# A change to a kernel

A Trainium2 kernel in raw Bass. Each change is traced through the code before it is run; then its result is given, and at the end why.

## The inputs

From the reference program:

~~~python
D_MODEL = 1024
BATCH = 1
SEQ = 512
DEPTH = 2
GRID_W = 64
ROPE_THETA = 500000.0
Q_BLOCK = 128
A_HEADS = 4
A_HEAD_DIM = 64
A_ROT = A_HEAD_DIM // 4
A_Q = A_HEADS * 2 * A_HEAD_DIM
A_K = A_HEADS * 2 * A_HEAD_DIM
A_V = A_HEADS * 2 * A_HEAD_DIM
B_HEADS = 8
B_NOPE = 64
B_ROPE = 32
B_V = 64
B_Q_RANK = 256
B_KV_RANK = 128
C_HEADS = 16
C_HEAD_DIM = 64
C_WIDTH = C_HEADS * C_HEAD_DIM
NA_ROWS = 8
NA_COLS = 16
N_GROUPS = 4
EXPERTS_PER_GROUP = 8
N_EXPERTS = N_GROUPS * EXPERTS_PER_GROUP
TOP_K = 2
D_EXPERT = 512
MOE_BLOCK = 128
DN_ALPHA = (2 * DEPTH) ** 0.25
DN_BETA = (8 * DEPTH) ** -0.25
LN_EPS = 1e-5
RMS_EPS = 1e-6
EVEN_IN = A_Q + A_K + A_V + B_Q_RANK + B_KV_RANK + B_ROPE
EVEN_SPLITS = (A_Q, A_Q + A_K, A_Q + A_K + A_V, A_Q + A_K + A_V + B_Q_RANK,
               A_Q + A_K + A_V + B_Q_RANK + B_KV_RANK)
EVEN_OUT = A_HEADS * 2 * A_HEAD_DIM + B_HEADS * B_V
N_EVEN = (DEPTH + 1) // 2
N_ODD = DEPTH // 2
RET_HEADS = 4
RET_DK = 128
RET_DV = 128
def setup_inputs(seed=0):
    out = dict(first_inputs(seed))
    for name, value in second_inputs(seed + 1).items():
        if name != "x":
            out[name + "_2"] = value
    return out
def setup_inputs(seed=0):
    import zlib
    import numpy as np
    out = dict(_drawn_inputs(seed))
    spreads = {}
    factors = {'even_lam_k2': 3.022,
     'even_subln_g': 4.19,
     'even_q_norm_g': 8.0,
     'even_kv_norm_g': 6.708,
     'odd_rel_bias': 8.0,
     'b_router_group': 7.7,
     'b_router_expert': 4.487,
     'norm_ffn_2': 3.04,
     'gdn_out_gain_2': 6.839,
     'lru_b_a_2': 200.0,
     'lru_b_x_2': 64.0,
     'ffn_conv_b_2': 5.498,
     'norm_final_2': 25.707,
     'lru_conv_b_2': 8.0,
     'lru_w_a_2': 3.055}
    for name, (base, spread) in spreads.items():
        noise = np.random.default_rng([zlib.crc32(name.encode()), seed]).standard_normal(out[name].shape)
        drawn = base * np.exp(spread * noise) if base else spread * noise
        out[name] = __import__('jax').numpy.asarray(drawn.astype(out[name].dtype))
    for name, factor in factors.items():
        out[name] = (out[name] * factor).astype(out[name].dtype)
    return out
~~~

## The kernel

This version passes the check below. Parts that the changes do not touch are left out, as marked.

~~~python
from contextlib import ExitStack
import math
import concourse.bass as bass
from concourse import mybir
ALU = mybir.AluOpType
ACT = mybir.ActivationFunctionType
F32 = mybir.dt.float32
F32R = mybir.dt.float32r
U32 = mybir.dt.uint32
I32 = mybir.dt.int32
AX_X = mybir.AxisListType.X
P = 128
D = 1024
S = 512
T = S // P
KD = D // P
BANK = 512
# ... lines 18 to 20 left out
B_HEADS, B_NOPE, B_ROPE, B_V = 8, 64, 32, 64
B_QK = B_NOPE + B_ROPE
B_Q_RANK, B_KV_RANK = 256, 128
EVEN_IN = 3 * A_QKV + B_Q_RANK + B_KV_RANK + B_ROPE
# ... lines 25 to 51 left out
        full = np.zeros((P, a.shape[1]), np.float32)
# ... lines 53 to 100 left out
        self.bank, self.n = bank, n
# ... lines 102 to 108 left out
        self.freed = [None] * 6
# ... lines 110 to 124 left out
        self.slot, self.loads, self.freed, self.nth = slot, loads, freed, nth
        self.nk, self.width, self.cols = nk, width, cols
        self.pair = slot // 2
def build(nc, a, out, stages=99):
    table, where = shape_constants()
    ctx = ExitStack()
    with ctx:
# ... lines 132 to 141 left out
        ring = sb_and_rounded("ring", [P, 4, 8 * BANK])
# ... lines 143 to 158 left out
        ident = k("ident")
        slots = [ring[:, i, :] for i in range(4)] + [big[:, 0:4096], big[:, 4096:8192]]
        psum = [ctx.enter_context(nc.psum_tensor(f"bank{i}", [P, BANK], F32)) for i in range(N_BANKS)]
        full = [sem(f"bank{i}_full") for i in range(N_BANKS)]
        drained = [sem(f"bank{i}_drained") for i in range(N_BANKS)]
# ... lines 164 to 176 left out
        def overflow(eng, waits=True):
            if waits:
                eng.wait_ge(signal("slots_ready").sem, signal("slots_ready").next(eng))
            return eng.value_load(n_over[0:1, 0:1], min_val=0, max_val=S)
        def ps(u):
            return psum[u.bank]
        plan = Plan()
        U, W = {}, {}
        def plan_linear(name, n, nk=KD, width=BANK, per_chunk=T, dmas=1, split=True):
            W[name], U[name] = [], []
            for o in range(0, n, width):
                c = plan.chunk(nk, width, min(width, n - o), dmas, split)
                u = plan.take(per_chunk)
                plan.freed[c.slot] = ("bank", u[-1])
                W[name].append(c)
                U[name].append(u)
        def plan_attention(name, groups, maps, outs, bias):
            U[name] = dict(qk=[None] * groups, bias=[None] * groups, s=[], t=[], o=[])
            n = groups * T
            u = U[name]
            def group(g):
                u["qk"][g] = plan.take(2)
# ... lines 199 to 212 stand in the diff
            base = list(plan.uses)
            U[f"moe{l}"] = base
            plan.freed[4] = plan.freed[5] = ("bank", U[f"route{l}"][0])
            plan.freed[1], plan.freed[3] = plan.freed[0], plan.freed[2]
            W[f"moe{l}"] = (list(plan.loads), list(plan.freed))
# ... lines 218 to 221 left out
            plan.freed[0] = ("bank", Use(3, base[3] + EXPERTS - 1))
            plan.freed[2] = ("bank", Use(6, base[6] + EXPERTS - 1))
            plan.slot = 0
        def plan_ffn(l):
# ... lines 226 to 229 left out
            for i, c in enumerate(W[f"ffn{l}_down"]):
                if i >= 2:
                    c.freed = ("down", l * (n - 1) + i - 1)
                plan.freed[c.slot] = ("bank", U[f"ffn{l}_down"][-1]) if i == n - 1 else ("down", l * (n - 1) + i + 1)
# ... lines 234 to 288 left out
        E = carve([("H", (T, EVEN_IN)), ("KC", (T, B_HEADS, B_QK)), ("QKT", (2, 2, S)), ("p", (2, 2, S)), ("WT", (2, 1, T, P))])
        E["QB"] = XT[:, 0:6, :].rearrange("p a b -> p (a b)").rearrange("p (t h d) -> p t h d", t=T, h=B_HEADS)
        E["VB"] = lnp[:, :, :].rearrange("p a b -> p (a b)").rearrange("p (t h d) -> p t h d", t=T, h=B_HEADS)
# ... lines 292 to 297 stand in the diff
        M["XET_lo"] = XH[:, 0:2, 0:KD * CAP].rearrange("p b (k c) -> p b k c", k=KD)
        M["HT_lo"] = XH[:, 2:4, 0:KE * CAP].rearrange("p b (k c) -> p b k c", k=KE)
# ... lines 300 to 302 left out
        R = carve([("A", (T, TOP_K, EXPERTS)), ("tmp", (T, TOP_K, EXPERTS)), ("M", (T, EXPERTS)), ("L", (T, ROUTES)),
                   ("LP", (T, 8)), ("g8", (T, 8)), ("e8", (T, 8)), ("v8", (T, 8)), ("sel", (T, 8, GROUPS))], 15616)
        N_ = carve([("GR", (T, 512)), ("GD", (T, 512)), ("QKVT", (12, S)), ("VR", (T, 512)), ("RQK", (T, 1024))])
# ... lines 306 to 313 left out
        for i, n in enumerate(("CT", "T1", "vn", "S", "sq", "rn", "gm", "t2")):
# ... lines 315 to 318 left out
        F_ = carve([("act", (KF, S)), ("cg", (2, S)), ("cv", (2, S)), ("hi", (7, S))])
# ... lines 320 to 362 left out
        sums, negmax, rcp = stat(64), stat(64), stat(64)
# ... lines 364 to 392 left out
        GATE, UP, DOWN = (0, 1), (2, 3), (4, 5)
# ... lines 394 to 426 left out
        def _(sp):
            def load(c, dst, src):
                slot = c.slot
                if c.freed is not None:
                    kind, by = c.freed
                    if kind == "bank":
                        sp.wait_ge(full[by.bank], by.n + 1)
                    else:
                        sp.wait_ge(signal("down_used").sem, by)
                sp.dma_start(dst, src).then_inc(loaded[slot], 16)
# ... lines 437 to 441 left out
            def load_experts(l):
                n0, freed = W[f"moe{l}"]
                base = U[f"moe{l}"]
                def expert_half(e, j):
                    w = a[("w_gate", "w_up", "w_down")[j // 2]][l][e]
                    if j in DOWN:
                        v = w.rearrange("(k p) (h n) -> h p k n", p=P, h=2)
                    else:
                        v = w.rearrange("(h k p) n -> h p k n", p=P, h=2)
                    sp.dma_start(expert_raw(j), v[j % 2]).then_inc(loaded[j], 16)
                def next_gate_up(e):
                    for b, js in ((2, GATE), (3, UP)):
                        sp.wait_ge(full[b], e + (base[b] + 1))
                        for j in js:
                            expert_half(e + 1, j)
                def next_down(e):
                    for b, j in ((5, DOWN[0]), (6, DOWN[1])):
                        sp.wait_ge(full[b], e + base[b])
                        expert_half(e, j)
                for s, js in enumerate((GATE, UP, DOWN)):
                    if freed[s] is not None:
                        sp.wait_ge(full[freed[s][1].bank], freed[s][1].n + 1)
                    for j in js:
                        expert_half(0, j)
                next_gate_up(0)
                with sp.Fori(1, EXPERTS - 1) as e:
                    next_gate_up(e)
                    next_down(e)
                next_down(EXPERTS - 1)
                with sp.If(overflow(sp) > 0):
                    for b in (2, 3, 6):
                        sp.wait_ge(full[b], base[b] + EXPERTS)
                    def weights(e):
                        for j, name in enumerate(("w_gate", "w_up", "w_down")):
                            nk, n = (KE, D) if j == 2 else (KD, D_EXPERT)
                            sp.dma_start(slot_kn(j, nk, n), a[name][l][e].rearrange("(k p) n -> p k n", p=P)).then_inc(
                                late(l, "loaded"), 16)
                    weights(0)
                    with sp.Fori(1, EXPERTS) as e:
                        sp.wait_ge(late(l, "added"), e * T)
                        weights(e)
                    sp.wait_ge(late(l, "added"), EXPERTS * T)
                for half in range(2):
                    sp.wait_ge(signal(f"y_stored{half}").sem, 16 * (EXPERTS // 2) * (l + 1))
            def load_ffn(l):
                up = a["ffn_w_up_2"][l].rearrange("(k p) (h n) -> p k h n", p=P, h=2)
                for i, c in enumerate(W[f"ffn{l}_up"]):
                    if c.freed is not None:
                        sp.wait_ge(full[c.freed[1].bank], c.freed[1].n + 1)
                    dst = slot_kn(c.slot).rearrange("p k (h n) -> p k h n", h=2)
                    for h in range(2):
                        sp.dma_start(dst[:, :, h, :], up[:, :, h, i * FF_COLS:(i + 1) * FF_COLS]).then_inc(loaded[c.slot], 16)
# ... lines 494 to 496 left out
            sp.dma_start(X[:, :, :], a["x"][0].rearrange("(t p) d -> p t d", p=P)).then_inc(signal("x_loaded").sem, 16)
# ... lines 498 to 518 left out
            sp.wait_ge(signal("out_ready").sem, signal("out_ready").next(sp, T))
            sp.dma_start(out[0].rearrange("(t p) d -> p t d", p=P), XH[:, :, :]).then_inc(signal("out_stored").sem, 16)
            sp.wait_ge(signal("out_stored").sem, signal("out_stored").next(sp, 16))
# ... lines 522 to 610 left out
        def _(act):
            def load(dst, src, name="small_loaded"):
                act.dma_start(dst, src).then_inc(signal(name).sem, 16)
            def transposed(name, dst=XT, gain=None, bias=None, gain_at=0):
                for i, u in enumerate(U[name]):
                    if gain is None:
                        act.wait_ge(full[u.bank], u.n + 1)
                        act.activation(dst[:, i, :], ps(u)[:, :], ACT.Copy).then_inc(drained[u.bank], 1)
                        act.wait_ge(drained[u.bank], u.n + 1)
                    elif bias is None:
                        act.wait_ge(full[u.bank], u.n + 1)
                        act.activation(dst[:, i, :], ps(u)[:, :], ACT.Copy, scale=col(gain, gain_at + i)).then_inc(
                            drained[u.bank], 1)
                        act.wait_ge(drained[u.bank], u.n + 1)
                    else:
                        act.wait_ge(full[u.bank], u.n + 1)
                        act.activation(dst[:, i, :], ps(u)[:, :], ACT.Identity, scale=col(gain, gain_at + i), bias=col(bias, gain_at + i)).then_inc(
                            drained[u.bank], 1)
                        act.wait_ge(drained[u.bank], u.n + 1)
            def round_chunk(c):
                act.wait_ge(loaded[c.slot], 16 * c.loads)
                for ks in pieces(c):
                    act.activation(one_pass(hi(c)[:, ks, :]), raw(c)[:, ks, :], ACT.Copy).then_inc(rounded[c.pair], 1)
# ... lines 634 to 636 left out
            def rounded_T(name, gain=None, bias=None, gain_at=0):
                for i, u in enumerate(U[name]):
                    act.wait_ge(full[u.bank], u.n + 1)
                    dst = one_pass(XT[:, i, :])
                    if gain is None:
                        act.activation(dst, ps(u)[:, :], ACT.Copy).then_inc(signal("xt_rounded").sem, 1)
                    elif bias is None:
                        act.activation(dst, ps(u)[:, :], ACT.Copy, scale=col(gain, gain_at + i)).then_inc(signal("xt_rounded").sem, 1)
                    else:
                        act.activation(dst, ps(u)[:, :], ACT.Identity, scale=col(gain, gain_at + i), bias=col(bias, gain_at + i)).then_inc(signal("xt_rounded").sem, 1)
            def linear(name, dst, n, width=BANK, split=True):
                for i, us in enumerate(U[name]):
# ... lines 649 to 651 left out
                    for t, u in enumerate(us):
                        act.wait_ge(full[u.bank], u.n + 1)
                        act.activation(dst[:, t, i * width:i * width + m], ps(u)[:, 0:m], ACT.Copy).then_inc(drained[u.bank], 1)
                        act.wait_ge(drained[u.bank], u.n + 1)
            def attention(name, then=None):
                c = att[name]
                u, buf, n = U[name], att[name]["buf"], att[name]["groups"] * T
                def group(g):
                    for j in range(2):
                        v = u["qk"][g][j]
                        act.wait_ge(full[v.bank], v.n + 1)
                        act.activation(buf["QKT"][0:c["width"], g % 2, j, :], ps(v)[0:c["width"], :], ACT.Copy).then_inc(
# ... lines 664 to 672 stand in the diff
                            act.wait_ge(signal("max_ready").sem, signal("max_ready").next(act))
# ... lines 674 to 697 stand in the diff
                act.wait_ge(signal("gdiff").sem, signal("gdiff").next(act))
                act.activation(gdiff, gdiff, ACT.Exp).then_inc(signal("gexp").sem, 1)
                act.wait_ge(signal("gexp").sem, signal("gexp").next(act))
                act.wait_ge(signal("ediff").sem, signal("ediff").next(act))
                act.activation(ediff, ediff, ACT.Exp).then_inc(signal("eexp").sem, 1)
                act.wait_ge(signal("eexp").sem, signal("eexp").next(act))
            def experts(l):
                base, us = U[f"moe{l}"], U[f"route{l}"]
                n0, freed = W[f"moe{l}"]
# ... lines 707 to 711 left out
                def round_half(e, j):
                    act.wait_ge(loaded[j], e * 16 + 16 * (n0[j] + 1))
                    act.activation(one_pass(expert_hi(j)), expert_raw(j), ACT.Copy).then_inc(signal("half_rounded").sem, 1)
                def rows_T(e, half):
                    for b in range(2):
                        wait_use(full, b, e)
                        act.activation(one_pass(M["XET"][:, half, 4 * b:4 * b + 4, :].rearrange("p k c -> p (k c)")),
                                       psum[b][:, 0:4 * CAP], ACT.Copy).then_inc(signal("rows_rounded").sem, 1)
# ... lines 720 to 722 left out
                def hidden_T(e, half):
                    wait_use(full, 4, e)
                    act.activation(one_pass(M["HT"][:, half, :, :].rearrange("p k c -> p (k c)")), psum[4][:, 0:KE * CAP], ACT.Copy).then_inc(signal("hidden_rounded").sem, 1)
                def out_rows(e, half, n, checked):
                    if checked:
                        act.wait_ge(signal(f"y_stored{half}").sem, n * 16 + 16 * (EXPERTS // 2) * l)
                    for h, b in enumerate((5, 6)):
                        wait_use(full, b, e)
                        act.activation(M["YE"][0:CAP, half, h * BANK:(h + 1) * BANK], psum[b][0:CAP, :], ACT.Copy).then_inc(drained[b], 1)
# ... lines 732 to 755 left out
                if freed[3] is not None:
                    act.wait_ge(full[freed[3][1].bank], freed[3][1].n + 1)
# ... lines 758 to 835 left out
            act.activation(one_pass(k("hankel")), k("hankel"), ACT.Copy).then_inc(signal("hankel_rounded").sem, 1)
            act.wait_ge(full[U["chan"][0].bank], U["chan"][0].n + 1)
            act.activation(chan[:, 0:512], ps(U["chan"][0])[:, :], ACT.Copy).then_inc(drained[U["chan"][0].bank], 1)
            act.wait_ge(drained[U["chan"][0].bank], U["chan"][0].n + 1)
            act.wait_ge(full[U["chan"][1].bank], U["chan"][1].n + 1)
            act.activation(chan[:, 512:n_chan], ps(U["chan"][1])[:, 0:n_chan - 512], ACT.Copy).then_inc(
# ... lines 842 to 845 left out
            for j, (o, w) in enumerate(((3 * A_QKV, B_Q_RANK), (3 * A_QKV + B_Q_RANK, B_KV_RANK))):
                for t in range(T):
                    ins = act.activation(E["tmp"][:, 0, 0:w], E["H"][:, t, o:o + w], ACT.Square,
                                         accum_out=ssq[:, j * T + t:j * T + t + 1])
# ... lines 850 to 856 left out
            act.activation(lam[:, 0:2], lam[:, 0:2], ACT.Exp).then_inc(signal("lam_exp").sem, 1)
            act.wait_ge(signal("lam_exp").sem, signal("lam_exp").next(act))
            transposed("lat_T", E["latT"])
            act.wait_ge(signal("rows_zeroed").sem, signal("rows_zeroed").next(act, 16))
            for t in range(T):
                for j in range(2):
                    u = U["uq"][0][2 * t + j]
                    act.wait_ge(full[u.bank], u.n + 1)
                    act.activation(E["QB"][:, t, 4 * j:4 * j + 4, :], ps(u)[:, 0:4 * B_QK].rearrange("p (h d) -> p h d", h=4), ACT.Copy).then_inc(
                        drained[u.bank], 1)
                    act.wait_ge(drained[u.bank], u.n + 1)
            for t in range(T):
                for j in range(2):
# ... lines 870 to 872 left out
                    act.activation(E["KC"][:, t, 4 * j:4 * j + 4, 0:B_NOPE], kv[:, :, 0:B_NOPE], ACT.Copy).then_inc(act_done.sem, 1)
                    act.wait_ge(act_done.sem, act_done.next(act))
                    act.activation(E["VB"][:, t, 4 * j:4 * j + 4, :], kv[:, :, B_NOPE:], ACT.Copy).then_inc(drained[u.bank], 1)
                    act.wait_ge(drained[u.bank], u.n + 1)
            if on(2):
# ... lines 878 to 883 stand in the diff
                route(0)
                experts(0)
                for c in W["qkv"][0:1]:
                    round_chunk(c)
                rounded_T("ln20_T", gain="ln2_g", bias="ln2_b")
            if on(5):
                linear("qkv", C["H"], 3 * D)
# ... lines 891 to 896 stand in the diff
                experts(1)
            if on(7):
                round_chunk(W["mix_in"][0])
# ... lines 900 to 902 left out
                for i in range(8):
# ... lines 904 to 916 left out
                    for t, u in enumerate(us):
                        act.wait_ge(full[u.bank], u.n + 1)
                        act.activation(dst[:, t, :], ps(u)[:, :], ACT.Silu if i in (3, 7) else ACT.Copy).then_inc(
# ... lines 920 to 922 left out
                act.activation(beta, gb[:, :, 0:GDN_HEADS], ACT.Tanh, scale=0.5).then_inc(act_done.sem, 1)
                act.wait_ge(act_done.sem, act_done.next(act))
                act.activation(sp1, sp1, ACT.Exp, scale=-1.0).then_inc(act_done.sem, 1)
                act.wait_ge(act_done.sem, act_done.next(act))
                act.activation(lam[:, 4:8], bcv("gdn_a_log_2"), ACT.Exp).then_inc(signal("ab_exp").sem, 1)
# ... lines 928 to 932 left out
                for h in range(RET_HEADS):
# ... lines 934 to 938 left out
                    for j in range(2):
                        u = U["ret"][h]["qk"][j]
                        act.wait_ge(full[u.bank], u.n + 1)
                        act.activation(N_["QKT"][:, h % 2, j, :], ps(u)[:, :], ACT.Copy).then_inc(drained[u.bank], 1)
                        act.wait_ge(drained[u.bank], u.n + 1)
                    for i in (2 * h, 2 * h + 1):
# ... lines 945 to 948 left out
                        act.activation(l2_buf[2 + i % 2], ps(u)[:, :], ACT.Sqrt, bias=k("eps")).then_inc(drained[u.bank], 1)
                        act.wait_ge(drained[u.bank], u.n + 1)
                for t in range(T):
# ... lines 952 to 955 left out
                    act.activation(G["eg"], ps(g["gc"][0])[:, :].rearrange("p (h c) -> p h c", h=GDN_HEADS), ACT.Exp).then_inc(
                        drained[g["gc"][0].bank], 1)
                    act.wait_ge(drained[g["gc"][0].bank], g["gc"][0].n + 1)
                    act.activation(ge8, gcol8, ACT.Exp).then_inc(act_done.sem, 1)
                    act.wait_ge(act_done.sem, act_done.next(act))
                    act.activation(G["dec"], G["dec"], ACT.Exp).then_inc(signal("dec_exp").sem, 1)
                    act.wait_ge(signal("dec_exp").sem, signal("dec_exp").next(act))
                    act.wait_ge(full[g["vt"][0].bank], g["vt"][0].n + 1)
                    act.activation(G["v"], ps(g["vt"][0])[:, :].rearrange("p (h c) -> p h c", h=GDN_HEADS), ACT.Copy).then_inc(
                        drained[g["vt"][0].bank], 1)
                    act.wait_ge(drained[g["vt"][0].bank], g["vt"][0].n + 1)
                    for l in range(LEVELS):
                        for q, (u, _, _) in enumerate(g["inv"][l]):
                            act.wait_ge(full[u.bank], u.n + 1)
                            act.activation(G["T1"][:, pair(q), :], ps(u)[:, 0:2 * P].rearrange("p (h c) -> p h c", h=2), ACT.Copy).then_inc(
# ... lines 971 to 974 left out
                    act.activation(G["wT"], ps(u)[:, :].rearrange("p (h c) -> p h c", h=GDN_HEADS), ACT.Copy).then_inc(
# ... lines 976 to 979 left out
                    act.activation(XH[:, t, 512:1024], ps(u)[:, :], ACT.Copy).then_inc(drained[u.bank], 1)
# ... lines 981 to 987 left out
            if on(9):
# ... lines 989 to 991 left out
                act.activation(sl1, sl1, ACT.Exp, scale=-1.0).then_inc(signal("lam_e").sem, 1)
# ... lines 993 to 1007 left out
                for m in range(KD):
# ... lines 1009 to 1012 left out
                    act.activation(XT[:, m, :], ps(ur)[:, :], ACT.Sigmoid, bias=col("lru_b_a_2", m)).then_inc(drained[ur.bank], 1)
                    act.wait_ge(drained[ur.bank], ur.n + 1)
                    act.wait_ge(full[ui.bank], ui.n + 1)
                    act.activation(L_["i"][:, m, :], ps(ui)[:, :], ACT.Sigmoid, bias=col("lru_b_x_2", m)).then_inc(
# ... lines 1017 to 1019 left out
                for m in range(KD):
                    act.wait_ge(signal("lru_x").sem, signal("lru_x").next(act))
                    r = XT[:, m, :]
                    act.activation(L_["xr"][:, m, :], r, ACT.Exp, scale=cvec[:, m:m + 1]).then_inc(signal("lru_a").sem, 1)
                    act.wait_ge(signal("lru_a").sem, signal("lru_a").next(act))
                    act.activation(r, r, ACT.Tanh, scale=cvec[:, m:m + 1]).then_inc(act_done.sem, 1)
# ... lines 1026 to 1029 left out
                for m in range(KD):
                    if m >= KD - 2:
                        act.wait_ge(signal("lru_arg").sem, signal("lru_arg").next(act))
                    act.activation(XT[:, m, :], XT[:, m, :], ACT.Sqrt, scale=-1.0).then_inc(signal("lru_root").sem, 1)
# ... lines 1034 to 1041 left out
        def _(pe):
# ... lines 1043 to 1102 left out
            def attention(name):
                c = att[name]
                u, buf, n, w = U[name], c["buf"], c["groups"] * T, c["width"]
                def group(g):
                    for j, src in enumerate((c["q"], c["k"])):
# ... lines 1108 to 1110 left out
                        for t in range(T):
                            ins = pe.transpose(ps(v)[0:w, t * P:(t + 1) * P], src(g, t), ident)
                        ins.then_inc(full[v.bank], 1)
                    if name == "C":
                        for j4, v in enumerate(u["bias"][g]):
                            if v.n:
                                pe.wait_ge(drained[v.bank], v.n)
                            for jj in range(16):
                                j = 16 * j4 + jj
                                sel = one_pass(k("hankel")[:, GRID_W - 1 - j:GRID_W - 1 - j + P])
                                ins = pe.matmul(ps(v)[:, 32 * jj:32 * jj + 32], sel, one_pass(rel_sb[:, 32 * g:32 * g + 32]),
# ... lines 1122 to 1128 stand in the diff
                            for v in u["qk"][g]:
                                pe.wait_ge(drained[v.bank], v.n + 1)
                        for m in range(c["maps"]):
# ... lines 1132 to 1134 left out
                            r = slice(c["rows"] * m, c["rows"] * (m + 1))
                            ins = pe.matmul(ps(v)[:, :], buf["QKT"][r, g % 2, 0, t * P:(t + 1) * P], buf["QKT"][r, g % 2, 1, :],
                                            start=True, stop=True)
# ... lines 1138 to 1165 stand in the diff
                base = U[f"moe{l}"]
                us = U[f"route{l}"]
# ... lines 1168 to 1181 left out
                    pe.matmul(ps(u)[:, t * EXPERTS:(t + 1) * EXPERTS], k("before"), R["M"][:, t, :], start=(t == 0), stop=True)
# ... lines 1183 to 1507 left out
        def _(dve):
            def rope(x1, x2, cos, sin, tmp, told):
                dve.tensor_tensor(tmp[0], x1, cos, ALU.mult).then_inc(dve_done.sem, 1)
                dve.wait_ge(dve_done.sem, dve_done.next(dve))
                dve.tensor_tensor(tmp[1], x2, sin, ALU.mult).then_inc(dve_done.sem, 1)
                dve.wait_ge(dve_done.sem, dve_done.next(dve))
                dve.tensor_tensor(tmp[2], x2, cos, ALU.mult).then_inc(dve_done.sem, 1)
                dve.wait_ge(dve_done.sem, dve_done.next(dve))
                dve.tensor_tensor(tmp[3], x1, sin, ALU.mult).then_inc(dve_done.sem, 1)
                dve.wait_ge(dve_done.sem, dve_done.next(dve))
                dve.tensor_tensor(x1, tmp[0], tmp[1], ALU.subtract).then_inc(dve_done.sem, 1)
# ... lines 1519 to 1526 left out
            def rest_of_chunk(c):
                for i, ks in enumerate(pieces(c)):
                    w = raw(c)[:, ks, :]
                    dve.wait_ge(rounded[c.pair], 2 * c.nth - 1 + i)
                    dve.tensor_tensor(one_pass(w), w, parts(hi(c)[:, ks, :]), ALU.subtract).then_inc(split[c.pair], 1)
            def rest_of_T(name, gain=None, bias=None, gain_at=0, dst=XH):
                for i, u in enumerate(U[name]):
# ... lines 1534 to 1542 left out
                    else:
                        dve.tensor_scalar(lo, x, col(gain, gain_at + i), col(bias, gain_at + i), ALU.mult, ALU.add).then_inc(
# ... lines 1545 to 1550 left out
            def residual(name, scale, after=None):
                for i, us in enumerate(U[name]):
                    if i == 1 and after:
                        rest_of_chunk(W[after][0])
                    for q, u in enumerate(us):
# ... lines 1556 to 1558 left out
                        dve.scalar_tensor_tensor(x, x, scale, ps(u)[:, :], ALU.mult, ALU.add).then_inc(drained[u.bank], 1)
# ... lines 1560 to 1596 left out
            def attention(name, then=None):
                c = att[name]
                u, buf, n = U[name], c["buf"], c["groups"] * T
                def bias(g):
                    for j4, v in enumerate(u["bias"][g]):
                        dve.wait_ge(full[v.bank], v.n + 1)
                        dst = buf["bias"][:, g % 2, :, :, 16 * j4:16 * j4 + 16].rearrange("p h s j -> p (h s) j")
                        src = ps(v)[:, :].rearrange("p (j q) -> p q j", j=16)
                        dve.tensor_tensor(dst, src, rep(k("window")[:, 16 * j4:16 * j4 + 16], 1, 32), ALU.add).then_inc(
                            drained[v.bank], 1)
# ... lines 1607 to 1625 stand in the diff
                                dve.wait_ge(drained[v.bank], v.n + 1)
                                dve.tensor_reduce(negmax[:, s:s + 1], p, AX_X, ALU.max).then_inc(dve_done.sem, 1)
                                dve.wait_ge(dve_done.sem, dve_done.next(dve))
                            else:
                                dve.tensor_reduce(negmax[:, s:s + 1], ps(v)[:, :], AX_X, ALU.max).then_inc(dve_done.sem, 1)
                                dve.wait_ge(dve_done.sem, dve_done.next(dve))
                            dve.tensor_scalar(negmax[:, s:s + 1], negmax[:, s:s + 1], -1.0 if name == "C" else -c["scale"], None, ALU.mult).then_inc(
                                signal("max_ready").sem, 1)
                            dve.wait_ge(signal("max_ready").sem, signal("max_ready").next(dve))
                        if name == "C" and t == 2 and g + 1 < c["groups"]:
                            bias(g + 1)
                    if 1 <= i <= n:
                        s = ((i - 1) * c["maps"]) % 64
                        for m in range(c["maps"]):
                            if name == "C":
                                dve.wait_ge(signal("exp_done").sem, signal("exp_done").next(dve))
                            else:
                                dve.wait_ge(drained[u["s"][i - 1][m].bank], u["s"][i - 1][m].n + 1)
# ... lines 1644 to 1661 stand in the diff
                                dve.wait_ge(drained[v.bank], v.n + 1)
                            else:
                                dve.tensor_scalar(c["o"](g2, o, t2), ps(v)[:, 0:c["dv"]], rcp[:, s:s + 1], None, ALU.mult).then_inc(
                                    drained[v.bank], 1)
                                dve.wait_ge(drained[v.bank], v.n + 1)
            def route(l):
# ... lines 1668 to 1737 left out
                dve.tensor_tensor(R["tmp"], R["A"], rep(pos, 2, TOP_K), ALU.mult).then_inc(drained[u.bank], 1)
                dve.wait_ge(drained[u.bank], u.n + 1)
                dve.tensor_reduce(pos2, R["tmp"], AX_X, ALU.add).then_inc(dve_done.sem, 1)
# ... lines 1741 to 1760 left out
            def experts(l, after=None):
# ... lines 1762 to 1815 left out
                with dve.If(overflow(dve, waits=False) > 0):
                    late_n = Signal(late(l, "steps"))
                    dve.tensor_tensor(R["tmp"], R["A"], rep(slotf, 3, EXPERTS), ALU.mult).then_inc(late_n.sem, 1)
# ... lines 1819 to 1854 left out
            def log1p(dst, e, w, ln, tmp):
                dve.tensor_scalar(tmp, w, 1.0, 1e-30, ALU.subtract, ALU.max).then_inc(dve_done.sem, 1)
                dve.wait_ge(dve_done.sem, dve_done.next(dve))
                dve.reciprocal(tmp, tmp).then_inc(dve_done.sem, 1)
                dve.wait_ge(dve_done.sem, dve_done.next(dve))
                dve.tensor_tensor(tmp, tmp, ln, ALU.mult).then_inc(dve_done.sem, 1)
                dve.wait_ge(dve_done.sem, dve_done.next(dve))
                dve.tensor_tensor(tmp, tmp, e, ALU.mult).then_inc(dve_done.sem, 1)
# ... lines 1863 to 1867 left out
                dve.tensor_tensor(dst, dst, tmp, ALU.add).then_inc(dve_done.sem, 1)
                dve.wait_ge(dve_done.sem, dve_done.next(dve))
            def delta_rule():
                dve.memset(G["S"], 0.0).then_inc(signal("state_ready").sem, 1)
                dve.wait_ge(signal("state_ready").sem, signal("state_ready").next(dve))
                for t in range(T):
# ... lines 1874 to 1918 left out
                    dve.tensor_copy(G["Inv"], rep(ident, 1, GDN_HEADS)).then_inc(dve_done.sem, 1)
                    dve.wait_ge(dve_done.sem, dve_done.next(dve))
                    dve.tensor_copy(G["InvT"], rep(ident, 1, GDN_HEADS)).then_inc(dve_done.sem, 1)
# ... lines 1922 to 1943 left out
                    dve.tensor_tensor(G["t2"], heads(u), bt, ALU.mult).then_inc(drained[u.bank], 1)
                    dve.wait_ge(drained[u.bank], u.n + 1)
                    dve.tensor_tensor(G["vn"], G["ub"], G["t2"], ALU.subtract).then_inc(signal("v_new").sem, 1)
# ... lines 1947 to 1949 left out
                    dve.tensor_tensor(G["S"], G["S"], rep(G["eg"][:, :, P - 1], 2, P), ALU.mult).then_inc(dve_done.sem, 1)
                    dve.wait_ge(dve_done.sem, dve_done.next(dve))
                    dve.tensor_tensor(G["S"], G["S"], heads(u), ALU.add).then_inc(drained[u.bank], 1)
# ... lines 1953 to 2002 left out
            for c in W["even_in"][1:]:
                rest_of_chunk(c)
# ... lines 2005 to 2010 left out
            lt = E["tmp"][:, 3, 0:128].rearrange("p (m d) -> p m d", m=2)
            dve.tensor_tensor(lt, lv[:, :, 0, :], lv[:, :, 1, :], ALU.mult).then_inc(dve_done.sem, 1)
# ... lines 2013 to 2019 stand in the diff
            rope(qk[:, :, :, 0:h], qk[:, :, :, h:2 * h], cs[0], cs[1], tmp, "rope_a")
            dve.wait_ge(signal("rstd_ready").sem, signal("rstd_ready").next(dve))
            for j, (o, n, name) in enumerate(((3 * A_QKV, B_Q_RANK, "even_q_norm_g"), (3 * A_QKV + B_Q_RANK, B_KV_RANK, "even_kv_norm_g"))):
                for t in range(T):
                    x = E["H"][:, t, o:o + n]
# ... lines 2025 to 2037 left out
            tmp = [E["tmp"][:, i, :].rearrange("p (t g d) -> p t g d", t=T, g=B_HEADS) for i in range(4)]
            rope(E["QB"][:, :, :, B_NOPE:B_NOPE + h], E["QB"][:, :, :, B_NOPE + h:], rep(cs[0], 2, B_HEADS), rep(cs[1], 2, B_HEADS), tmp, "rope_b")
            kr = E["H"][:, :, EVEN_IN - B_ROPE:EVEN_IN]
            tmp = [E["tmp"][:, i, 0:T * h].rearrange("p (t d) -> p t d", t=T) for i in range(4)]
            rope(kr[:, :, 0:h], kr[:, :, h:], cs[0], cs[1], tmp, None)
            dve.tensor_copy(E["KC"][:, :, :, B_NOPE:], rep(kr, 2, B_HEADS)).then_inc(signal("rope_b").sem, 1)
            dve.wait_ge(signal("rope_b").sem, signal("rope_b").next(dve))
            if on(2):
                attention("A")
                attention("B", "even_o")
                o = XH[:, :, 0:512]
                sq = E["H"][:, :, 0:512]
# ... lines 2050 to 2057 left out
                for t in range(T):
# ... lines 2059 to 2063 left out
                        ins.then_inc(signal("a_normed").sem, 1)
                        dve.wait_ge(signal("a_normed").sem, signal("a_normed").next(dve))
                    else:
# ... lines 2067 to 2072 stand in the diff
            if on(4):
                route(0)
                dve.wait_ge(signal("x_applied").sem, signal("x_applied").next(dve, T))
                experts(0, "qkv" if on(5) else None)
                layer_norm()
            if on(5):
                rest_of_T("ln20_T", gain="ln2_g", bias="ln2_b", dst=x_lo)
                for c in W["qkv"][1:]:
                    rest_of_chunk(c)
# ... lines 2082 to 2087 stand in the diff
                route(1)
                dve.wait_ge(signal("x_applied").sem, signal("x_applied").next(dve, T))
                experts(1, "mix_in" if on(7) else None)
                layer_norm(apply=True)
            if on(7):
                rms()
                rest_of_T("rms0_T", gain="norm_mix_2")
                for i in range(8):
                    if i < 7:
                        rest_of_chunk(W["mix_in"][i + 1])
                    if i == 3:
# ... lines 2099 to 2102 left out
                        for t in range(T):
                            x = N_["RQK"][:, t, :].rearrange("p (g d) -> p g d", d=HEAD)
                            cs = [rep(k(f"rr_{f}")[:, t * h:(t + 1) * h], 1, 8) for f in ("cos", "sin")]
                            tmp = [N_["rt"][:, i, :, :] for i in range(4)]
                            rope(x[:, :, 0:h], x[:, :, h:], cs[0], cs[1], tmp, "rotated" if t == T - 1 else None)
# ... lines 2108 to 2277 left out
~~~

## The check

Each version is built for the chip and then run in the instruction-level simulator with its race detector on. The run must end, and the outputs must be finite and agree with the reference within bounds. A version can fail by a data race, a semaphore race, a deadlock, NaN or inf, wrong values, a read of memory that it has not written, or a refusal by the build. The simulator fills memory that was never written with NaN and refuses most reads of bytes that still belong to an earlier tile.

## Change 1, to the kernel above

~~~diff
--- before.py
+++ after.py
@@ -199,14 +199,14 @@
                 if bias:
                     u["bias"][g] = plan.take(4)
             group(0)
-            for i in range(n + 2):
+            for i in range(n + 3):
                 if i < n:
                     u["s"].append(plan.take(maps))
                     if i % T == 2 and i // T + 1 < groups:
                         group(i // T + 1)
-                if 1 <= i <= n:
+                if 2 <= i < n + 2:
                     u["t"].append(plan.take(outs))
-                if i >= 2:
+                if i >= 3:
                     u["o"].append(plan.take(outs))
         def plan_moe(l):
             U[f"route{l}"] = plan.take(T + 1)
@@ -292,6 +292,8 @@
         E["latT"] = E["p"].rearrange("p a b s -> p (a b) s")
         E["tmp"] = E["QKT"].rearrange("p a b s -> p (a b) s")
         C = carve([("H", (T, 3 * D)), ("QKT", (2, 2, S)), ("p", (2, 2, S))])
+        for b in (E, C):
+            b["p"] = [b["p"][:, 0, :, :], b["p"][:, 1, :, :], ring[:, 3, 0:2 * S].rearrange("p (m s) -> p m s", m=2)]
         C["WT"] = lnp[:, :, :].rearrange("p b (o t q) -> p b o t q", o=2, t=T)
         C["bias"] = XT[:, :, :].rearrange("p a b -> p (a b)").rearrange("p (b h s j) -> p b h s j", b=2, h=2, j=GRID_W)
         M = carve([("XE", (2, D)), ("XET", (2, KD, CAP)), ("hid", (2, D_EXPERT)), ("HT", (2, KE, CAP)), ("YE", (2, D))], 8192)
@@ -664,9 +666,9 @@
                             drained[v.bank], 1)
                         act.wait_ge(drained[v.bank], v.n + 1)
                 group(0)
-                for i in range(n + 1):
-                    if then and i in (6, 8):
-                        round_chunk(W[then][i // 2 - 3])
+                for i in range(n + 2):
+                    if then and i == 6:
+                        round_chunk(W[then][0])
                     if i < n:
                         for m in range(c["maps"]):
                             s = i * c["maps"] + m
@@ -674,24 +676,24 @@
                             v = u["s"][i][m]
                             j = s % 64
                             if name == "C":
-                                p = buf["p"][:, i % 2, m, :]
+                                p = buf["p"][i % 3][:, m, :]
                                 act.activation(p, p, ACT.Exp, bias=negmax[:, j:j + 1], accum_out=sums[:, j:j + 1]).then_inc(
                                     signal("exp_done").sem, 1)
                                 act.wait_ge(signal("exp_done").sem, signal("exp_done").next(act))
                             else:
                                 act.wait_ge(full[v.bank], v.n + 1)
-                                act.activation(buf["p"][:, i % 2, m, :], ps(v)[:, :], ACT.Exp, bias=negmax[:, j:j + 1], scale=c["scale"], accum_out=sums[:, j:j + 1]).then_inc(
+                                act.activation(buf["p"][i % 3][:, m, :], ps(v)[:, :], ACT.Exp, bias=negmax[:, j:j + 1], scale=c["scale"], accum_out=sums[:, j:j + 1]).then_inc(
                                     drained[v.bank], 1)
                                 act.wait_ge(drained[v.bank], v.n + 1)
                         if i % T == 2 and i // T + 1 < c["groups"]:
                             group(i // T + 1)
-                    if i >= 1:
+                    if i >= 2:
                         for o in range(c["outs"]):
-                            if i >= 3:
-                                act.wait_ge(full[u["o"][i - 3][o].bank], u["o"][i - 3][o].n + 1)
-                            v = u["t"][i - 1][o]
+                            if i >= 4:
+                                act.wait_ge(full[u["o"][i - 4][o].bank], u["o"][i - 4][o].n + 1)
+                            v = u["t"][i - 2][o]
                             act.wait_ge(full[v.bank], v.n + 1)
-                            act.activation(buf["WT"][:, (i - 1) % 2, o, :, :].rearrange("p t q -> p (t q)"), ps(v)[:, :], ACT.Copy).then_inc(
+                            act.activation(buf["WT"][:, (i - 2) % 2, o, :, :].rearrange("p t q -> p (t q)"), ps(v)[:, :], ACT.Copy).then_inc(
                                 drained[v.bank], 1)
                             act.wait_ge(drained[v.bank], v.n + 1)
             def route(l):
@@ -878,6 +880,7 @@
                 attention("A")
                 attention("B", "even_o")
                 rounded_T("o0_T")
+                round_chunk(W["even_o"][1])
             if on(3):
                 transposed("ln10_T", gain="ln1_g", bias="ln1_b")
             if on(4):
@@ -891,6 +894,7 @@
                 act.wait_ge(signal("x_applied").sem, signal("x_applied").next(act, 2 * T))
                 attention("C", "odd_o")
                 rounded_T("o1_T")
+                round_chunk(W["odd_o"][1])
                 transposed("ln11_T", gain="ln1_g", bias="ln1_b", gain_at=KD)
             if on(6):
                 route(1)
@@ -1122,7 +1126,7 @@
                                                 start=True, stop=True)
                             ins.then_inc(full[v.bank], 1)
                 group(0)
-                for i in range(n + 2):
+                for i in range(n + 3):
                     g, t = divmod(i, T)
                     if i < n:
                         if t == 0:
@@ -1138,28 +1142,28 @@
                             ins.then_inc(full[v.bank], 1)
                         if t == 2 and g + 1 < c["groups"]:
                             group(g + 1)
-                    if 1 <= i <= n:
+                    if 2 <= i < n + 2:
                         for o in range(c["outs"]):
-                            v = u["t"][i - 1][o]
+                            v = u["t"][i - 2][o]
                             if name == "A":
                                 pe.wait_ge(signal("mixed").sem, signal("mixed").next(pe))
                             elif name == "B":
-                                pe.wait_ge(drained[u["s"][i - 1][o].bank], u["s"][i - 1][o].n + 1)
+                                pe.wait_ge(drained[u["s"][i - 2][o].bank], u["s"][i - 2][o].n + 1)
                             else:
                                 pe.wait_ge(signal("exp_done").sem, signal("exp_done").next(pe))
                             if v.n:
                                 pe.wait_ge(drained[v.bank], v.n)
                             for kt in range(T):
-                                ins = pe.transpose(ps(v)[:, kt * P:(kt + 1) * P], buf["p"][:, (i - 1) % 2, o, kt * P:(kt + 1) * P], ident)
+                                ins = pe.transpose(ps(v)[:, kt * P:(kt + 1) * P], buf["p"][(i - 2) % 3][:, o, kt * P:(kt + 1) * P], ident)
                             ins.then_inc(full[v.bank], 1)
-                    if i >= 2:
+                    if i >= 3:
                         for o in range(c["outs"]):
-                            pe.wait_ge(drained[u["t"][i - 2][o].bank], u["t"][i - 2][o].n + 1)
-                            v = u["o"][i - 2][o]
+                            pe.wait_ge(drained[u["t"][i - 3][o].bank], u["t"][i - 3][o].n + 1)
+                            v = u["o"][i - 3][o]
                             if v.n:
                                 pe.wait_ge(drained[v.bank], v.n)
                             for kt in range(T):
-                                ins = pe.matmul(ps(v)[:, 0:c["dv"]], buf["WT"][:, (i - 2) % 2, o, kt, :], c["v"]((i - 2) // T, o, kt),
+                                ins = pe.matmul(ps(v)[:, 0:c["dv"]], buf["WT"][:, (i - 3) % 2, o, kt, :], c["v"]((i - 3) // T, o, kt),
                                                 start=(kt == 0), stop=(kt == T - 1))
                             ins.then_inc(full[v.bank], 1)
             def experts(l):
@@ -1607,19 +1611,19 @@
                         dve.wait_ge(drained[v.bank], v.n + 1)
                 if name == "C":
                     bias(0)
-                for i in range(n + 2):
+                for i in range(n + 3):
                     g, t = divmod(i, T)
-                    if then and i in (6, 8):
-                        rest_of_chunk(W[then][i // 2 - 3])
+                    if then and i == 6:
+                        rest_of_chunk(W[then][0])
                     if i < n:
                         for m in range(c["maps"]):
                             s = (i * c["maps"] + m) % 64
                             v = u["s"][i][m]
                             dve.wait_ge(full[v.bank], v.n + 1)
                             if name == "C":
-                                if i >= 2:
-                                    dve.wait_ge(full[u["t"][i - 2][m].bank], u["t"][i - 2][m].n + 1)
-                                p = buf["p"][:, i % 2, m, :]
+                                if i >= 3:
+                                    dve.wait_ge(full[u["t"][i - 3][m].bank], u["t"][i - 3][m].n + 1)
+                                p = buf["p"][i % 3][:, m, :]
                                 b = buf["bias"][:, g % 2, m, 7 - 2 * t:15 - 2 * t, :].rearrange("p s j -> p (s j)")
                                 dve.scalar_tensor_tensor(p, ps(v)[:, :], c["scale"], b, ALU.mult, ALU.add).then_inc(
                                     drained[v.bank], 1)
@@ -1644,18 +1648,18 @@
                         dve.reciprocal(rcp[:, s:s + c["maps"]], sums[:, s:s + c["maps"]]).then_inc(dve_done.sem, 1)
                         dve.wait_ge(dve_done.sem, dve_done.next(dve))
                         if name == "A":
-                            p0, p1 = (buf["p"][:, (i - 1) % 2, m, :] for m in range(2))
+                            p0, p1 = (buf["p"][(i - 1) % 3][:, m, :] for m in range(2))
                             dve.tensor_scalar(p1, p1, rcp[:, s + 1:s + 2], lam[:, 2:3], ALU.mult, ALU.mult).then_inc(
                                 dve_done.sem, 1)
                             dve.wait_ge(dve_done.sem, dve_done.next(dve))
                             dve.scalar_tensor_tensor(p0, p0, rcp[:, s:s + 1], p1, ALU.mult, ALU.add).then_inc(
                                 signal("mixed").sem, 1)
                             dve.wait_ge(signal("mixed").sem, signal("mixed").next(dve))
-                    if i >= 2:
-                        g2, t2 = divmod(i - 2, T)
+                    if i >= 3:
+                        g2, t2 = divmod(i - 3, T)
                         for o in range(c["outs"]):
-                            v = u["o"][i - 2][o]
-                            s = ((i - 2) * c["maps"] + o) % 64
+                            v = u["o"][i - 3][o]
+                            s = ((i - 3) * c["maps"] + o) % 64
                             dve.wait_ge(full[v.bank], v.n + 1)
                             if name == "A":
                                 dve.tensor_copy(c["o"](g2, o, t2), ps(v)[:, 0:c["dv"]]).then_inc(drained[v.bank], 1)
@@ -2013,7 +2017,7 @@
             dve.wait_ge(dve_done.sem, dve_done.next(dve))
             dve.tensor_reduce(lam[:, 0:2], lt, AX_X, ALU.add).then_inc(signal("lam_dots").sem, 1)
             dve.wait_ge(signal("lam_dots").sem, signal("lam_dots").next(dve))
-            tmp = [E["p"][:, i // 2, i % 2, :].rearrange("p (t g d) -> p t g d", t=T, g=16) for i in range(4)]
+            tmp = [E["p"][i // 2][:, i % 2, :].rearrange("p (t g d) -> p t g d", t=T, g=16) for i in range(4)]
             qk = E["H"][:, :, 0:2 * A_QKV].rearrange("p t (g d) -> p t g d", d=A_DIM)
             h = A_ROT // 2
             cs = [rep(k(f"ra_{f}").rearrange("p (t d) -> p t d", t=T), 2, 16) for f in ("cos", "sin")]
@@ -2067,6 +2071,7 @@
                         ins.then_inc(dve_done.sem, 1)
                         dve.wait_ge(dve_done.sem, dve_done.next(dve))
                 rest_of_T("o0_T")
+                rest_of_chunk(W["even_o"][1])
                 residual("even_o", ALPHA)
             if on(3):
                 layer_norm()
@@ -2082,6 +2087,7 @@
                 dve.wait_ge(signal("x_applied").sem, signal("x_applied").next(dve, T))
                 attention("C", "odd_o")
                 rest_of_T("o1_T")
+                rest_of_chunk(W["odd_o"][1])
                 residual("odd_o", ALPHA)
                 layer_norm()
             if on(6):
~~~

### Trace

1. Hunks in order.
- Plan: the loop runs n+3 trips, with t taken at 2 <= i < n+2 and o at i >= 3.
- Carve: `b["p"]` becomes three [P,2,512] views, the third being `ring[:, 3, 0:2*S]`.
- Act attention: n+2 trips, p index i%3, t(i-2), WT slot (i-2)%2. Only `W[then][0]` is rounded, at i==6.
- Act layers: `round_chunk` of even_o[1] and odd_o[1] comes after rounded_T.
- PE: s(i), t(i-2), o(i-3), p index (i-2)%3, WT (i-3)%2.
- DVE: n+3 trips, p guard t(i-3), mix in `(i-1)%3`, outputs o(i-3), rest_of_chunk[1] moved after rest_of_T.
- The rope scratch is reindexed for the list.

2. Do the plan and PE order still agree? The plan takes s(i), then group(g+1) when i%4==2, then t(i-2), then o(i-3). PE issues `u["s"][i]`, group, `u["t"][i - 2]` at 2 <= i < n+2, `u["o"][i - 3]` at i >= 3. Trip 0 is s(0). Trip 2 is s(2), group(1), t(0). Trip 3 is s(3), t(1), o(0). Trip n+1 is t(n-1), o(n-2). Trip n+2 is o(n-1). Each list gets n entries, and use numbers rise in issue order.

3. Are the trip counts of the other engines right? Act range(n+2) reaches i=n+1, so t(n-1) is copied. DVE range(n+3) reaches i=n+2, so o(n-1) is drained. The reciprocal stays at 1 <= i <= n. No use is left undrained.

4. Can act's exp(i) in A or B overwrite a p still being read? It writes `buf["p"][i % 3]`, last held by i-3. For i=3 that is p[0], read by t(0). Act at i=2 did `act.wait_ge(full[v.bank], v.n + 1)` for t(0) before trip 3 began. For i=10 the holder is 7, and trip 9 waited t(7). The full increment sits on the transpose that read p. DVE's mix of that map precedes it through `signal("mixed")`.

5. In C the first writer is DVE. At i=3 it waits `full[u["t"][i - 3][m].bank]`, which is t(0)[m], before writing p[0] map m. Act's exp into that p precedes the transpose through exp_done. At i=31, p[1] was held by 28, and t(28) is the guard.

6. WT: act at i=4 writes WT[0] and waits o(0). At i=5 it writes WT[1] and waits o(1). PE o(i-3) at i=3 reads WT[0] after `drained[u["t"][i - 3][o].bank]`, so parity agrees. When B starts, i=2 and i=3 have no o guard while A's last two o matmuls read WT. B's t(0) full comes from a later PE instruction, and the Trainium skill's TensorE page says MATMULs start and complete in program order, so that full implies A's o matmuls ended.

7. Does the deeper pipeline deadlock over banks? The lines of `take` are left out; eight banks in rotation is the natural case to run. C start: group(0) takes 0-5, s(0) 6-7, s(1) 0-1, s(2) 2-3, qk(1) 4-5, bias(1) 6,7,0,1, t(0) 2-3. Bias(1) needs s(0), s(1) drained by DVE trips 0 and 1, which ask for no t. t(0) needs s(2) drained by DVE trip 2, which has no p guard since i<3. Trip 3: s(3) takes 4-5, needing act's group(1) copies of trip 2; exp(2) precedes those and needs only DVE trip 2. t(1) takes 6-7 and o(0) 0-1, needing bias(1) drained by DVE trip 2.

8. A middle C trip without a group has six takes. s(i) reuses o(i-5), t(i-2) reuses s(i-1), and o(i-3) reuses t(i-3). Those drains belong to trips i-2, i-1 and i-1. A start: qk 0-1, s(0) 2-3, s(1) 4-5, s(2) 6-7, qk(1) 0-1, t(0) 2, s(3) 3-4, t(1) 5, o(0) 6. The latest demand is exp(2), which needs max(2) only. No cycle appears.

9. Do cross-engine waits match counts? Act at i=4 waits o(0) full, issued in PE trip 3. PE trip 3's o(0) waits t(0) drained in act trip 2. Mixed(i-2) comes from DVE trip i-1, before PE trip i needs it. Exp_done is consumed per (i,o) in order with C's two maps and two outs.

10. rcp: at trip i, DVE reads index `((i - 3) * c["maps"]) % 64`, written on DVE in trip i-2 and waited on through dve_done. Within one loop it could be overwritten no sooner than 32 trips later at two maps.

11. Who else uses ring slot 3? Slots are 4096 columns; p[2] takes columns 0-1023 and is fp32, like the raw slots. `self.pair = slot // 2` with `plan.freed[1], plan.freed[3] = plan.freed[0], plan.freed[2]` indicates a split chunk loads slot 2 and keeps its rounded part in slot 3. The bodies of `chunk` and `hi` are left out.

12. Which output chunk owns pair 1? After `plan.slot = 0`, qkv has 3072/512 = 6 chunks in alternating pairs, so odd_o[0] takes pair 0 and odd_o[1] pair 1. For even, even_in has 4 chunks (1952 columns), then uq and ukv one each by `U["uq"][0]`. If each advances one pair, even_o[0] is pair 0. How a non-split chunk advances is not printed. That is the open point, since i==6 rounding into pair 1 would hit p[2] in B.

13. Earlier users of slot 3: the last even_in or qkv rounded part is read by PE matmuls and by DVE's subtract, which PE must consume first. The first p[2] write is at i=2, after full of s(2), a later PE increment. That orders both. A ukv weight there would likewise have been read by PE before attention.

14. Later users: even_o[1] is rounded by act after attention, when act has waited every t full, including all p[2] transposes. The same holds for C. Does a consumer then wait in a circle? Act does rounded_T then round_chunk; DVE does rest_of_T then rest_of_chunk, which waits `rounded[c.pair]`; then residual. PE supplies the o0_T transposes before its chunk 1 matmuls, so neither side is circular. Chunk 0 stays at i==6 on both engines.

15. Could expert loads reach slot 3 early? Sp waits freed[0], freed[1] and freed[2], which are output-projection uses after attention, and act waits `freed[3]`.

16. Aliases: `E["latT"]` is made from `E["p"]` before the list replaces it. Rope scratch `E["p"][i // 2][:, i % 2, :]` for i=0..3 names the same four rows as before. In attention every p view is read only after exp or the bias add wrote it. Operands stay in SBUF, starting at partition 0.

17. Weighing: the riskiest new access is p[2] in ring slot 3. It is closed by act's full wait on every t, followed by the moved `round_chunk(W["even_o"][1])`, given pair 0 for even_o[0]. No fault follows from the printed lines. The forecast is a pass, with the residual risk a data race over slot 3.

Verdict before the run: it passes the check (chance of passing: 83 in 100).

### Result

The version failed with a semaphore race.

~~~text
SemaphoreRace: SP (I-77) increments semaphore 118:slot2_loaded from 64 to 80 and is not ordered after Activation (I-1419)'s wait for it >= 64, which can be met by SP (I-72) (incremented it to 64) and also by this update: on hardware the wait may pass after either.
~~~

## Why change 1 failed

Another version passed the same check. Against the failing version:

~~~diff
--- before.py
+++ after.py
@@ -460,11 +460,9 @@
                     for b, j in ((5, DOWN[0]), (6, DOWN[1])):
                         sp.wait_ge(full[b], e + base[b])
                         expert_half(e, j)
-                for s, js in enumerate((GATE, UP, DOWN)):
-                    if freed[s] is not None:
-                        sp.wait_ge(full[freed[s][1].bank], freed[s][1].n + 1)
-                    for j in js:
-                        expert_half(0, j)
+                sp.wait_ge(full[freed[2][1].bank], freed[2][1].n + 1)
+                for j in GATE + UP + DOWN:
+                    expert_half(0, j)
                 next_gate_up(0)
                 with sp.Fori(1, EXPERTS - 1) as e:
                     next_gate_up(e)
~~~

The reported wait fits `act.wait_ge(loaded[c.slot], 16 * c.loads)` in the moved `round_chunk(W["even_o"][1])`: slot 2's fourth load gives 16*4 = 64. SP I-77, taking the semaphore from 64 to 80, is `expert_half(0, 2)`, the first UP load: the repair changes only the waits before the first expert halves, and j = 2 is the one among them that raises `loaded[2]`.

Before that load SP waits only on `freed[1]`. `plan.freed[1], plan.freed[3] = plan.freed[0], plan.freed[2]` makes it pair 0's entry, the last bank use of even_o[0]. Those matmuls need chunk 0 and the rounded o0_T, but not chunk 1. `full` can therefore rise, and SP can issue I-77, while act has not yet passed its wait. The deciding rule is the message's: an increment that could also meet a wait must be ordered after that wait, or after the increments that the wait counted; I-77 is ordered after neither.

The repair waits on `freed[2]`, even_o[1]'s last use, before any of the six halves. Those matmuls need chunk 1 rounded, so act's wait is over. This is a real cure, and it serves layer 1 too.

A chip is exposed as well. No printed wait of SP's shows that I-72 has landed, and the DMA page says two DMAs in flight sharing a semaphore can let a wait pass on the later one's early completions. Act could then round partly loaded weights. I-72 is issued much earlier, so this is improbable; not run.

The trace in hindsight. Step 15 went wrong: "Sp waits freed[0], freed[1] and freed[2], which are output-projection uses after attention". It lumped three waits together and asked only about bytes in slot 3. It assumed that any output-projection use comes after both chunks have been rounded.

Step 11 had quoted the line that copies `freed[0]` into `freed[1]`, yet used it only to guess at pairing. With `for s, js in enumerate((GATE, UP, DOWN))`, `UP = (2, 3)` and `.then_inc(loaded[j], 16)`, it shows `loaded[2]` raised after chunk 0's use alone.

Step 14 checked the moved rounding for circular waits and p[2] overwrites, never for the next increment of the semaphore it waits on. Before the change, act rounded chunk 1 at i == 8 inside attention, ahead of `rounded_T("o0_T")`, so even_o[0]'s matmuls implied that the wait had passed. Step 12 left slot 2's order open; the message's 64, four loads of 16, fits even_o[1] there. Step 17 rested on steps 14 and 15 when it said "No fault follows from the printed lines", and it placed the remaining risk in slot 3's bytes instead of in slot 2's load semaphore. No second fault was named.

To carry over. When a wait on a shared load semaphore is moved later, find the next DMA that increments that semaphore and check that its issuer's own wait still implies that the moved wait has passed, or that the increments which the moved wait counts have been made. Index the semaphore and the freed entry separately, since here `loaded[2]` was guarded by `freed[1]`.
